# A change to a kernel

A Trainium2 kernel in raw Bass. Each change is traced through the code before it is run; then its result is given, and at the end why.

## The inputs

From the reference program:

~~~python
D_MODEL = 1024
BATCH = 1
SEQ = 512
DEPTH = 2
N_HEADS_A = 8
HEAD_DIM_A = 64
WIDTH_A = N_HEADS_A * HEAD_DIM_A
DILATED_PATTERNS = ((128, 1), (512, 4), (2048, 16))
N_POOL_GROUPS = 4
POOL_WINDOWS = (2, 4, 8, 16)
WIDTH_B = D_MODEL // 2
POOL_GROUP_DIM = WIDTH_B // N_POOL_GROUPS
MIX_WIDTH_EVEN = WIDTH_A + WIDTH_B
IN_WIDTH_EVEN = 3 * WIDTH_A + WIDTH_B
REL_BUCKETS = 32
REL_MAX_DISTANCE = 2048
N_HEADS_C = 4
INNER_C = 2 * D_MODEL
HEAD_DIM_C = INNER_C // N_HEADS_C
CONV_WIDTH = 4
QKV_BLOCK = 4
MLSTM_CHUNK = 64
D_FF = 256 * ((8 * D_MODEL // 3 + 255) // 256)
FFN_RESIDUAL = 0.5
RMS_EPS = 1e-6
N_EVEN = (DEPTH + 1) // 2
N_ODD = DEPTH // 2
kernel_name = 'hybrid_dilated_pool_mlstm_macaron'
~~~

The reference program's inputs, by name, type and shape:

~~~text
x: float32 [1, 512, 1024]
rel_bias: float32 [32, 8]
norm_gains: float32 [2, 3, 1024]
ffn_w_gate: float32 [2, 2, 1024, 2816]
ffn_w_up: float32 [2, 2, 1024, 2816]
ffn_w_down: float32 [2, 2, 2816, 1024]
ev_w_in: float32 [1, 1024, 2048]
ev_q_gain: float32 [1, 64]
ev_k_gain: float32 [1, 64]
ev_pool_w: float32 [1, 4, 128, 128]
ev_pool_scale: float32 [1, 512]
ev_w_out: float32 [1, 1024, 1024]
od_w_in: float32 [1, 1024, 4096]
od_conv_w: float32 [1, 4, 2048]
od_conv_b: float32 [1, 2048]
od_wq: float32 [1, 512, 4, 4]
od_wk: float32 [1, 512, 4, 4]
od_wv: float32 [1, 512, 4, 4]
od_w_gates: float32 [1, 6144, 8]
od_b_gates: float32 [1, 8]
od_skip: float32 [1, 2048]
od_out_gain: float32 [1, 2048]
od_w_out: float32 [1, 2048, 1024]
~~~

## The kernel

This version passes the check below. Parts that the changes do not touch are left out, as marked.

~~~python
import math
from contextlib import ExitStack
import numpy as np
import concourse.bass as bass
from concourse import mybir
F32 = mybir.dt.float32
F32R = mybir.dt.float32r
ACT = mybir.ActivationFunctionType
ALU = mybir.AluOpType
P = 128
T = 512
DM = 1024
# ... lines 13 to 18 left out
EPS = 1e-6
# ... lines 20 to 27 left out
HC = 4
INNER = 2 * DM
CT = INNER // P
HT_ = CT // HC
EC = INNER // HC
TAPS = 4
TT = T // P
Q_FFN = (0, 19, 32, 57)
Q_EIN, Q_EOUT = 13, 17
Q_OIN, Q_OOUT = 45, 53
Q_END = 70
PLAIN = (4, 4, 3, 3)
# ... lines 40 to 45 left out
C_NORM, C_CONV, C_CONVB, C_SKIP, C_GAIN, C_PSC, C_QG, C_KG, C_BG = 0, 48, 112, 128, 144, 160, 164, 165, 166
NPAR = 167
K_ID, K_ONE, K_HS, K_MASK, K_FIX, K_SEL, K_ROW = 0, 128, 256, 384, 416, 480, 516
# ... lines 49 to 54 left out
def shape_constants():
# ... lines 56 to 80 left out
            log_count[z] = math.log(count[z])
    hot[BUCKETS] = (log_count.view(np.uint32) & np.uint32(0xFFFFF000)).view(np.float32)
    hot[BUCKETS + 1] = log_count - hot[BUCKETS]
# ... lines 84 to 100 stand in the diff
    return {item: r for r, item in enumerate(items)}
def trunk(nc, xT, par_d, cst_d, hot_d, relb_d, w3_d, wgr_d, poolw_d, pick_d, gu_d, down_d, down2_d, ein_d, eout_d,
          oin_d, oout_d, skew_d, out_d):
    ctx = ExitStack()
    with ctx:
# ... lines 106 to 110 left out
        RSTD = sb("RSTD", [P, T])
        SQ = sb("SQ", [P, T])
        PAR = sb("PAR", [P, NPAR])
        CST = sb("CST", [P, NCST])
        W3 = sb("W3", [P, 5, CT, 4])
        WP = sb("WP", [P, 2 * CT, 2 * HC])
        EPST = sb("EPST", [P, 1])
        QG = sb("QG", [P, 1])
        ATT = sb("ATT", [P, 3, 4 * HA])
        ACOL = sb("ACOL", [P, TT, HC])
        WPS = sb("WPS", [P, 2 * CT, 4 * HC], F32R)
        SELR = sb("SELR", [P, HC + 1], F32R)
# ... lines 123 to 128 left out
        TB = T * 4
        ring0 = region("ring", 2 * SLOTS * KMAX * P * 4)
        xr0 = region("x_region", 16 * TB)
# ... lines 132 to 134 left out
        def at(name, shape, base, offset, dt=F32):
            return nc.alloc_sbuf_tensor_at(name, shape, dt, offset=base + offset)
# ... lines 137 to 139 left out
        LO = [at(f"LO{s}", [P, KMAX * P], ring0, 2 * s * SB, F32R) for s in range(SLOTS)]
        HI = [at(f"HI{s}", [P, KMAX * P], ring0, (2 * s + 1) * SB, F32R) for s in range(SLOTS)]
        TMP = at("TMP", [P, 8, T], tmp0, 0)
        XH = at("XH", [P, KX, T], xr0, 0, F32R)
        XL = at("XL", [P, KX, T], xr0, 8 * TB, F32R)
        HH = at("HH", [P, 8, T], hr0, 0, F32R)
# ... lines 146 to 151 left out
        SQB = at("SQB", [P, 8, T], e0, 8 * TB)
# ... lines 153 to 161 left out
        WGR = at("WGR", [P, 3, CT, 4, 2 * HC], e0, 29 * TB)
        XM = at("XM", [P, CT, T], e0, 0)
        XC = at("XC", [P, CT, T], e0, CT * TB)
        MEM = at("MEM", [P, 2, T], e0, 2 * CT * TB, F32R)
        GXH = at("GXH", [P, 2, T], tmp0, 2 * TB, F32R)
        GXL = at("GXL", [P, 2, T], tmp0, 4 * TB, F32R)
        BD0 = at("BD0", [P, 3, HT_, P], tmp0, 5 * TB)
        YH = at("YH", [P, CT, T], e0, 0, F32R)
        YL = at("YL", [P, CT, T], e0, CT * TB, F32R)
        SZ = at("SZ", [P, CT, T], hr0, 0)
        Q = at("Q", [P, HT_, T], xr0, 0)
        AM = at("AM", [P, HT_, P], xr0, 4 * TB)
        AM0 = at("AM0", [P, HT_, P], tmp0, 2 * TB)
        PO = [0] + [sum(T - P * i for i in range(j)) for j in range(1, TT + 1)]
        PTL = at("PTL", [P, PO[TT]], xr0, 5 * TB, F32R)
        PTH = at("PTH", [P, PO[TT]], xr0, 8 * TB, F32R)
        VH = at("VH", [P, CT, T], e0, 0, F32R)
# ... lines 179 to 184 stand in the diff
        ASR = at("ASR", [P, 2, 4, T], e0, 8 * TB)
        ASL = at("ASL", [P, 2, 4, T], e0, 8 * TB, F32R)
        ASH = at("ASH", [P, 2, 4, T], e0, 24 * TB, F32R)
        MID = at("MID", [P, 4, TH_], e0, 32 * TB)
        DRAW = at("DRAW", [P, KMAX * P], tmp0, 4 * TB)
        DLO = at("DLO", [P, KMAX * P], tmp0, 4 * TB, F32R)
        DHI = at("DHI", [P, KMAX * P], tmp0, 6 * TB, F32R)
        PAIR = [RING[:, 4 * b * KMAX * P:4 * (b + 1) * KMAX * P] for b in range(2)]
# ... lines 193 to 197 left out
        def par(col):
            return PAR[:, col:col + 1]
        BANKS = ctx.enter_context(nc.psum_tensor("BANKS", [P, 8, T], F32))
        PS = [BANKS[:, b, :] for b in range(8)]
# ... lines 202 to 225 left out
        tap0, conv_step, xc_ready, sz_ready, prep_ready = (
            sem(n) for n in ("tap0", "conv_step", "xc_ready", "sz_ready", "prep_ready"))
        gate_sum, gate_rows, fg_rows, fg_abs, log_rows = (
            sem(n) for n in ("gate_sum", "gate_rows", "fg_rows", "fg_abs", "log_rows"))
        a_rows, m_rows, mem_hi, mem_lo, sel_ready, a_turned, acol_ready = (
            sem(n) for n in ("a_rows", "m_rows", "mem_hi", "mem_lo", "sel_ready", "a_turned", "acol_ready"))
        bd_ready, item_done = sem("bd_ready"), sem("item_done")
        item_read = [sem(f"item_read{b}") for b in range(3)]
        wt_exp, wt_ready = sem("wt_exp"), sem("wt_ready")
        vh_ready, pth_ready, ptl_ready = sem("vh_ready"), sem("pth_ready"), sem("ptl_ready")
        num_done, den_abs, num_sq, ssq_step, tstd_ready, num_read = (
            sem(n) for n in ("num_done", "den_abs", "num_sq", "ssq_step", "tstd_ready", "num_read"))
        y_pre, y_ready, yh_ready, yl_ready = (sem(n) for n in ("y_pre", "y_ready", "yh_ready", "yl_ready"))
# ... lines 239 to 243 left out
        sum_made, sum_hi, sum_lo = sem("sum_made"), sem("sum_hi"), sem("sum_lo")
        late_in = [sem(f"late_in{s}") for s in range(SLOTS)]
        early_in, early_hi, early_lo, early_done, early_half, early_free = (
# ... lines 247 to 253 stand in the diff
        STEPS = [(hp, i) for hp in range(HA // 2) for i in range(TT)]
        NS = len(STEPS)
        V_STEP = {2 * m - 2 + c: (m, c) for m in (1, 2, 3) for c in range(2)}
# ... lines 257 to 260 left out
        ATTN_AT = {4 * hp + 5: hp for hp in range(HA // 2 - 1)}
        ATTN_BANK = (5, 4, 0, 1, 2, 3, 6, 7)
        SPREAD = (4, 0, 5, 1, 6, 2, 7, 3)
        SPREAD_BANK = (4, 5, 6, 7, 5, 4, 6, 7)
        def mix_bank(m):
            return 5 - m % 2
        def read_out(eng, item):
            r = ITEM[item]
            eng.wait_ge(item_read[r % 3], r // 3 + 1)
        def read_through(eng, item):
            for r in range(ITEM[item] - 2, ITEM[item] + 1):
                eng.wait_ge(item_read[r % 3], r // 3 + 1)
# ... lines 273 to 296 left out
        def _(sp):
# ... lines 298 to 304 left out
            def block_ffn(f, q0, after):
# ... lines 306 to 335 left out
                if f == 0:
                    sp.wait_ge(early_done, EARLY)
                    sp.dma_start(RELB[:], relb_d).then_inc(hot_in, 16)
                    sp.dma_start(HOT[:], hot_d).then_inc(hot_in, 16)
                    sp.dma_start(PICK[:], pick_d).then_inc(prep_in, 16)
                    sp.dma_start(POOLW[:], poolw_d).then_inc(prep_in, 16)
                if f == 2:
                    sp.dma_start(WGR[:].rearrange("p a c o n -> p (a c o n)"), wgr_d).then_inc(prep_in, 16)
                for j in range(SLOTS if after is not None else 0):
                    load(q0 + NU // 4 + 2, j, after[j])
            def projection(q0, n, src, after):
                with sp.Fori(1, n) as i:
                    for j in range(SLOTS):
# ... lines 349 to 355 stand in the diff
                sp.dma_start(X[:, 2 * j:2 * j + 2, :], xT[:, 2 * j:2 * j + 2, :]).then_inc(x_in[j], 16)
                if j == 0:
                    sp.dma_start(RAW[0][:], gu_d[0, 0]).then_inc(weights_in[0], 16)
            for j in range(1, SLOTS):
                sp.dma_start(RAW[j][:], gu_d[0, j]).then_inc(weights_in[j], 16)
            sp.dma_start(CST[:], cst_d).then_inc(cst_in, 16)
            sp.dma_start(W3[:], w3_d).then_inc(prep_in, 16)
# ... lines 363 to 394 left out
        def _(pe):
# ... lines 396 to 704 left out
            def odd_mixer():
# ... lines 706 to 708 left out
                def bank(item):
                    r = ITEM[item]
                    if r >= 3:
                        pe.wait_ge(item_read[r % 3], r // 3)
                    return PS[5 + r % 3]
# ... lines 714 to 720 left out
                for u in range(4, 2 * CT):
# ... lines 722 to 734 left out
                    if z == 13:
                        pe.wait_ge(a_rows, 1)
                        for j in range(TT):
                            last = pe.transpose(PS[6][:, HC * j:HC * j + HC], TMP[0:HC, 4, j * P:j * P + P],
                                                ident[0:HC, 0:HC])
                        last.then_inc(a_turned, 1)
# ... lines 741 to 743 left out
                def mean_square(h):
                    ps = bank((h, "ms", 0))
# ... lines 746 to 779 stand in the diff
                    for j in range(TT):
                        pe.wait_ge(ptl_ready, TT * h + j + 1)
                        pth, ptl = PTH[:, PO[j]:PO[j + 1]], PTL[:, PO[j]:PO[j + 1]]
                        keys, end = slice(j * P, j * P + P), j == TT - 1
                        for c in range(HT_):
                            if h and j == 0:
                                pe.wait_ge(num_read, HT_ * (h - 1) + c + 1)
# ... lines 787 to 793 stand in the diff
                            joined(h + 1)
                    last.then_inc(num_done, 1)
                def y_tile_ready(half):
                    return lambda k: pe.wait_ge(yl_ready, 8 * half + k + 1)
                for half in range(2):
# ... lines 799 to 805 stand in the diff
                            if half == 0 and q == 1 and j == 0:
                                pe.wait_ge(num_read, CT)
                            unit(Q_OOUT + 2 * half + q, j, KX, lambda k: YH[:, 8 * half + k, :],
                                 lambda k: YL[:, 8 * half + k, :], bank=OUT_BANKS[j] if first else None,
# ... lines 810 to 819 left out
        def _(act):
            steps = [0]
            def link(ins):
                steps[0] += 1
                ins.then_inc(scalar_step, 1)
                act.wait_ge(scalar_step, steps[0])
# ... lines 826 to 859 left out
            def forms_behind(f, m):
                if m in (2, 4, 6):
                    form_inputs(f, m // 2 - 1)
                if m in (3, 5):
                    form_split(f, m // 2 - 1)
            def block_ffn(f, q0, r, after):
                base = 4 * q0
                def split(n, cols):
                    j = n % SLOTS
                    act.wait_ge(weights_in[j], 16 * ((base + n) // 4 + 1))
                    if LATE[f] == 7 and NU <= n < NU + KX:
                        act.wait_ge(late_in[j], 16 * (2 * (f - 2) + (n - NU) // SLOTS + 1))
                    act.activation(HI[j][:, cols], RAW[j][:, cols], ACT.Copy).then_inc(hi_ready, 1)
# ... lines 873 to 893 left out
                whole, right = slice(0, KMAX * P), slice(4 * P, KMAX * P)
                now, first, late = GAIN_OF[f], PLAIN[f], slice(0, LATE[f] * P)
                if f == 0:
# ... lines 897 to 899 left out
                    split(4, whole)
                    form_inputs(f, 1)
                    form_split(f, 0)
                    silu(0, 1.0)
# ... lines 904 to 914 stand in the diff
                    silu(2, 1.0)
                    h_high(2)
                elif f == 1:
# ... lines 918 to 1032 left out
                def attended(hp):
                    act.wait_ge(pv_done, 8 * hp + 8)
                    act.activation(HH[:, hp, :], PS[6 + hp % 2][:], ACT.Copy).then_inc(attn_hi, 1)
# ... lines 1036 to 1063 left out
            def odd_mixer():
# ... lines 1065 to 1078 left out
                def read(h, name, c, out, **kw):
                    r = ITEM[(h, name, c)]
                    act.wait_ge(item_done, r + 1)
                    ins = act.activation(out, PS[5 + r % 3][:], ACT.Copy, **kw)
                    ins.then_inc(item_read[r % 3], 1)
                    return r
                for lq in range(8):
                    for j in range(SLOTS):
# ... lines 1087 to 1095 left out
                        if c < CT:
                            if c == 13:
                                act.wait_ge(prep_ready, 2)
                            act.activation(XC[:, c, :], XM[:, c, :], ACT.Identity, scale=par(C_CONV + 3 * CT + c),
                                           bias=par(C_CONVB + c)).then_inc(tap0, 1)
# ... lines 1101 to 1106 left out
                        if c == 4:
                            act.wait_ge(prep_ready, 2)
                            act.activation(WPS[:, :, 0:8], WP[:], ACT.Copy).then_inc(wps_hi, 1)
# ... lines 1110 to 1113 left out
                        if c == CT + 14:
                            act.wait_ge(mem_lo, 1)
                            read(0, "A", 0, AM0[:], scale=EC ** -0.5)
                        if c == CT + 12:
                            act.wait_ge(m_rows, 1)
# ... lines 1119 to 1173 stand in the diff
                        residual_tile(Q_OOUT + lq, j, 5 if lq >= 2 else None, 4 * (lq % 2) + j)
                        split_hi(Q_OOUT + lq + 1, j, 8)
# ... lines 1176 to 1182 stand in the diff
            split_hi(0, 0, 8)
            for m in range(KX):
                act.wait_ge(x_in[m // 2], 16)
# ... lines 1186 to 1204 left out
        def _(dve):
            steps = [0]
            def link(ins):
                steps[0] += 1
                ins.then_inc(vector_step, 1)
                dve.wait_ge(vector_step, steps[0])
            def split_lo(q, j, kt):
                dve.wait_ge(hi_ready, 4 * q + j + 1)
                dve.tensor_tensor(LO[j][:, 0:kt * P], RAW[j][:, 0:kt * P], HI[j][:, 0:kt * P].bitcast(F32),
                                  ALU.subtract).then_inc(lo_ready, 1)
            def split_unit(n):
                split_lo(n // SLOTS, n % SLOTS, 8)
            def new_x_tile(r, n):
                m = x_order(r)[n]
                dve.wait_ge(xh_ready, 8 * r + n + 1)
                dve.scalar_tensor_tensor(XL[:, m, :], X[:, m, :], par(C_NORM + 8 * r + m), XH[:, m, :].bitcast(F32),
                                         ALU.mult, ALU.subtract).then_inc(xl_ready, 1)
# ... lines 1222 to 1231 left out
            def residual_add(q, j, n, factor, bank=None):
                m = PAIRED[n]
                dve.wait_ge(unit_done, 4 * q + j + 1)
                dve.scalar_tensor_tensor(X[:, m, :], PS[j if bank is None else bank][:], factor, X[:, m, :], ALU.mult,
                                         ALU.add).then_inc(bank_free, 1)
# ... lines 1237 to 1252 left out
            def forms_behind(f, m):
                if m in (2, 4, 6):
                    form(f, m // 2 - 1)
                if m in (3, 5):
                    form_split(f, m // 2 - 1)
            def block_ffn(f, q0, r, after):
                base = 4 * q0
                def split(n, cols):
                    j = n % SLOTS
                    dve.wait_ge(hi_ready, base + n + 1)
                    dve.tensor_tensor(LO[j][:, cols], RAW[j][:, cols], HI[j][:, cols].bitcast(F32),
                                      ALU.subtract).then_inc(lo_ready, 1)
# ... lines 1265 to 1343 left out
                whole, right = slice(0, KMAX * P), slice(4 * P, KMAX * P)
                now, first, late = GAIN_OF[f], PLAIN[f], slice(0, LATE[f] * P)
                if f == 0:
# ... lines 1347 to 1349 left out
                    split(4, whole)
# ... lines 1351 to 1353 left out
                    up(0)
                    split(5, whole)
# ... lines 1356 to 1365 stand in the diff
                    up(2)
                    sums_first(first)
                elif f == 1:
# ... lines 1369 to 1478 left out
            def even_mixer():
# ... lines 1480 to 1526 left out
                def pooled(m):
# ... lines 1528 to 1531 left out
                    dve.tensor_tensor(X[:, m, :], PS[mix_bank(m)][:], X[:, m, :],
                                      ALU.add).then_inc(bank_free if m % 2 else half_free, 1)
                def attended(hp):
                    dve.wait_ge(attn_hi, hp + 1)
                    dve.tensor_tensor(HL[:, hp, :], PS[6 + hp % 2][:], HH[:, hp, :].bitcast(F32),
                                      ALU.subtract).then_inc(attn_lo, 1)
                dve.wait_ge(skew_in, 16 * HA)
# ... lines 1539 to 1544 stand in the diff
                    if st == 0:
                        for n in range(5, 8):
                            norm_rows(n)
                    if st - 1 in POOL_AT:
                        g = POOL_AT[st - 1]
                        dve.wait_ge(pool_hi, g + 1)
                        dve.scalar_tensor_tensor(HL[:, 4 + g, :], PS[7][:], par(C_PSC + g),
# ... lines 1552 to 1558 stand in the diff
                    if m < 8:
                        if m % 2:
# ... lines 1561 to 1563 left out
                        dve.tensor_tensor(X[:, m, :], PS[ATTN_BANK[m]][:], X[:, m, :],
                                          ALU.add).then_inc(bank_free if m % 2 else half_free, 1)
                    if m:
                        new_x_tile(2, m - 1)
# ... lines 1568 to 1574 left out
            def odd_mixer():
# ... lines 1576 to 1595 left out
                for lq in range(8):
                    for j in range(SLOTS):
# ... lines 1598 to 1607 left out
                        if c == CT + 13:
                            for n in range(2):
                                dve.wait_ge(mem_hi, n + 1)
                                last = dve.tensor_tensor(MEM[32:32 + HC, n, :], TMP[0:HC, 2 + n, :],
                                                         MEM[0:HC, n, :].bitcast(F32), ALU.subtract)
                            last.then_inc(mem_lo, 1)
                            dve.wait_ge(a_turned, 1)
                            dve.tensor_copy(ACOL[:].rearrange("p j h -> p (j h)"),
                                            PS[6][:, 0:TT * HC]).then_inc(acol_ready, 1)
                def item(h, name, c):
                    r = ITEM[(h, name, c)]
# ... lines 1619 to 1697 stand in the diff
            split_lo(0, 0, 8)
            for m in range(KX):
                new_x_tile(0, m)
            for m in range(KX):
                if m in (0, 5):
                    split_lo(0, 1 if m == 0 else 2, 8)
# ... lines 1704 to 1721 left out
        def _(pool):
            steps = [0]
            def link(ins):
                steps[0] += 1
                ins.then_inc(pool_step, 1)
                pool.wait_ge(pool_step, steps[0])
# ... lines 1728 to 1761 left out
            def gate_weights():
                pool.wait_ge(prep_in, 64)
                flat = [CT, 4, 2 * HC]
                for t in range(3):
                    last = pool.tensor_tensor(WGR[:, t], WGR[:, t], W3[:, t].unsqueeze(3).to_broadcast([P] + flat),
# ... lines 1767 to 1769 left out
                for n, t in enumerate((0, 2)):
                    out = WP[:, n * CT:(n + 1) * CT, :]
                    link(pool.tensor_tensor(out, WGR[:, t, :, 0, :], WGR[:, t, :, 1, :], ALU.add))
                    link(pool.tensor_tensor(out, out, WGR[:, t, :, 2, :], ALU.add))
                    pool.tensor_tensor(out, out, WGR[:, t, :, 3, :], ALU.add).then_inc(prep_ready, 1)
            def block_diagonals(h):
                if h:
                    pool.wait_ge(item_done, ITEM[(h - 1, "v", HT_ - 1)] + 1)
                mask = CST[:, K_MASK:K_MASK + 32].unsqueeze(1).unsqueeze(3).to_broadcast([P, HT_, 32, 4])
                for t in range(3):
                    w = W3[:, (3, 4, 2)[t], HT_ * h:HT_ * h + HT_, :].unsqueeze(2).to_broadcast([P, HT_, 32, 4])
# ... lines 1781 to 1797 stand in the diff
            pool.memset(TMP[:, 4, :], 0.0).then_inc(rows_clear, 1)
            for g in range(NG):
# ... lines 1800 to 1809 left out
            pool.memset(MEM[:].bitcast(F32), 0.0)
            pool.wait_ge(wps_hi, 1)
            pool.wait_ge(prep_ready, 2)
            pool.tensor_tensor(WPS[:, :, 8:16], WP[:], WPS[:, :, 0:8].bitcast(F32), ALU.subtract).then_inc(wps_lo, 1)
            for n in range(2 * CT):
                pool.wait_ge(gate_hi, n + 1)
                pool.tensor_tensor(GXL[:, n % 2, :], (XM if n % 2 else XC)[:, n // 2, :],
                                   GXH[:, n % 2, :].bitcast(F32), ALU.subtract).then_inc(gate_lo, 1)
            pool.wait_ge(gate_sum, 2 * CT)
# ... lines 1819 to 1835 stand in the diff
def tiles(w):
    i, o = w.shape
    return w.reshape(i // P, P, o // P, P).transpose(2, 1, 0, 3).reshape(o // P, P, (i // P) * P)
def lay_out(a):
# ... lines 1840 to 1842 left out
    w["gu"] = np.stack([np.stack([tiles(gate[f]), tiles(up[f])], 1).reshape(2 * FT, P, KMAX * P) for f in range(NFFN)])
    w["down"] = np.stack([np.concatenate([tiles(down[f][t * 1024:t * 1024 + 1024]) for t in range(2)])
# ... lines 1845 to 1851 left out
    bias = np.zeros((P, 1), np.float32)
# ... lines 1853 to 1867 left out
def kernel(**inputs):
# ... lines 1869 to 1875 left out
    args = [nc.dram_tensor(n + "_dram", w[n].shape, F32, kind="ExternalInput").ap() for n in names]
    args.append(nc.dram_tensor("skew_dram", (HA, P, BW), F32, kind="Internal").ap())
    args.append(nc.dram_tensor("out_dram", (P, KX, T), F32, kind="ExternalOutput").ap())
# ... lines 1879 to 1882 left out
~~~

## The check

Each version is built for the chip and then run in the instruction-level simulator with its race detector on. The run must end, and the outputs must be finite and agree with the reference within bounds. A version can fail by a data race, a semaphore race, a deadlock, NaN or inf, wrong values, a read of memory that it has not written, or a refusal by the build. The simulator fills memory that was never written with NaN and refuses most reads of bytes that still belong to an earlier tile.

## Change 1, to the kernel above

~~~diff
--- before.py
+++ after.py
@@ -84,17 +84,19 @@
     pick = np.zeros((P, 8 * P), np.float32)
     pick[0:16] = np.concatenate([c[:, K_HS + 16 * m:K_HS + 16 * m + 16].T for m in range(8)], 1)
     return c, hot, pick
+def head_order(h):
+    start = [("q", 0), ("q", 1), ("v", 0), ("q", 2), ("q", 3), ("M", 0), ("v", 1)]
+    if h == 0:
+        middle = [("v", 2), ("v", 3), ("EM", 0), ("s", 0), ("s", 1)]
+    else:
+        middle = [("ms", 0), ("EM", 0), ("v", 2), ("s", 0), ("v", 3), ("s", 1)]
+    return start + middle + [("s", 2), ("s", 3)]
 def core_items():
     items = []
     for h in range(HC):
         if h == 0:
             items.append((0, "A", 0))
-        items += [(h, "q", c) for c in range(HT_)]
-        items += [(h, "v", 0), (h, "v", 1)]
-        if h:
-            items.append((h - 1, "ms", 0))
-        items += [(h, "v", 2), (h, "M", 0), (h, "EM", 0), (h, "v", 3)]
-        items += [(h, "s", j) for j in range(TT)]
+        items += [(h - (name == "ms"), name, c) for name, c in head_order(h)]
         if h + 1 < HC:
             items.append((h + 1, "A", 0))
     items.append((HC - 1, "ms", 0))
@@ -179,6 +181,9 @@
         VL = at("VL", [P, HT_, T], ring0, 6 * SB, F32R)
         BD = at("BD", [P, 3, HT_, P], xr0, 12 * TB)
         SQX = at("SQX", [P, T], xr0, 15 * TB)
+        SQY = at("SQY", [P, T], xr0, 21 * TB // 2)
+        WT2 = at("WT2", [P, 2 * P], xr0, 15 * TB // 2)
+        WT = [TMP[:, 0, :], TMP[:, 1, 0:3 * P], WT2[:], TMP[:, 1, 3 * P:T]]
         BF = at("BF", [P, 4, 4, TH_], e0, 0, F32R)
         BFR = at("BFR", [P, 4, 4, TH_], e0, 16 * TB)
         BFL = at("BFL", [P, 4, 4, TH_], e0, 16 * TB, F32R)
@@ -247,7 +252,7 @@
             sem(n) for n in ("early_in", "early_hi", "early_lo", "early_done", "early_half", "early_free"))
         vector_step, scalar_step, pool_step = sem("vector_step"), sem("scalar_step"), sem("pool_step")
         ITEM = core_items()
-        OUT_BANKS = (4, 6, 7, 5)
+        OUT_BANKS = (6, 7, 4, 5)
         STAGED_AT = {1: range(0, 4), 3: range(4, 8), 4: range(8, 12), 5: range(12, 16)}
         N_EIN, N_EOUT = 4 * Q_EIN, 4 * Q_EOUT
         N_V, N_POOL, N_ATTN = N_EIN + 12, N_EOUT, N_EOUT + 4
@@ -349,7 +354,7 @@
                         load(q0 + i, j, src[i * 4 + j])
                 for j in range(SLOTS):
                     if q0 == Q_OIN and j == 3:
-                        sp.wait_ge(num_done, HC)
+                        sp.wait_ge(num_done, 5 * HC)
                     load(q0 + n, j, after[j])
             sp.dma_start(PAR[:], par_d).then_inc(par_in, 16)
             for j in range(SLOTS):
@@ -746,34 +751,46 @@
                     pe.wait_ge(ssq_step, 3 * h + 3)
                     pe.matmul(ps[:], ones, SQ[:], start=True, stop=True).then_inc(item_done, 1)
                 pe.wait_ge(acol_ready, 1)
+                def query(h, c):
+                    ps = bank((h, "q", c))
+                    pe.matmul(ps[:], (AM if h else AM0)[:, c, :], XC[:, HT_ * h + c, :], start=True,
+                              stop=True).then_inc(item_done, 1)
+                def value(h, c):
+                    ps = bank((h, "v", c))
+                    for j in range(TT):
+                        last = pe.matmul(ps[:, j * P:j * P + P], XM[:, HT_ * h + c, j * P:j * P + P],
+                                         (BD if h else BD0)[:, 2, c, :], start=True, stop=True)
+                    last.then_inc(item_done, 1)
+                def row(h, n, name):
+                    if h == 0 and n == 0:
+                        pe.wait_ge(mem_lo, 1)
+                        pe.wait_ge(sel_ready, 1)
+                    ps = bank((h, name, 0))
+                    pe.matmul(ps[:], SELR[:, h:h + 1].to_broadcast([P, P]), MEM[:, n, :], start=True,
+                              stop=True).then_inc(item_done, 1)
+                def score(h, j):
+                    if j == 0:
+                        read_through(pe, (h, "q", HT_ - 1))
+                    ps = bank((h, "s", j))
+                    for c in range(HT_):
+                        last = pe.matmul(ps[:, 0:T - P * j], XC[:, HT_ * h + c, j * P:j * P + P], Q[:, c, j * P:],
+                                         start=(c == 0), stop=(c == HT_ - 1))
+                    last.then_inc(item_done, 1)
                 for h in range(HC):
                     read_through(pe, (h, "A", 0))
-                    for c in range(HT_):
-                        ps = bank((h, "q", c))
-                        pe.matmul(ps[:], (AM if h else AM0)[:, c, :], XC[:, HT_ * h + c, :], start=True,
-                                  stop=True).then_inc(item_done, 1)
-                    for c in range(HT_):
-                        ps = bank((h, "v", c))
-                        for j in range(TT):
-                            last = pe.matmul(ps[:, j * P:j * P + P], XM[:, HT_ * h + c, j * P:j * P + P],
-                                             (BD if h else BD0)[:, 2, c, :], start=True, stop=True)
-                        last.then_inc(item_done, 1)
-                        if h and c == 1:
+                    for name, c in head_order(h):
+                        if name == "q":
+                            query(h, c)
+                        elif name == "v":
+                            value(h, c)
+                        elif name == "M":
+                            row(h, 0, "M")
+                        elif name == "EM":
+                            row(h, 1, "EM")
+                        elif name == "ms":
                             mean_square(h - 1)
-                        if h == 0 and c == 2:
-                            pe.wait_ge(mem_lo, 1)
-                            pe.wait_ge(sel_ready, 1)
-                        pick = SELR[:, h:h + 1].to_broadcast([P, P])
-                        for n, name in enumerate(("M", "EM")) if c == 2 else ():
-                            ps = bank((h, name, 0))
-                            pe.matmul(ps[:], pick, MEM[:, n, :], start=True, stop=True).then_inc(item_done, 1)
-                    read_through(pe, (h, "q", HT_ - 1))
-                    for j in range(TT):
-                        ps = bank((h, "s", j))
-                        for c in range(HT_):
-                            last = pe.matmul(ps[:, 0:T - P * j], XC[:, HT_ * h + c, j * P:j * P + P], Q[:, c, j * P:],
-                                             start=(c == 0), stop=(c == HT_ - 1))
-                        last.then_inc(item_done, 1)
+                        else:
+                            score(h, c)
                     if h == 0:
                         pe.wait_ge(bank_free, 4 * Q_OOUT + 4)
                     one = SELR[:, HC:HC + 1].to_broadcast([P, P])
@@ -787,7 +804,9 @@
                             vh = VH[:, HT_ * h + c, keys]
                             pe.matmul(PS[c][:, j * P:], vh, pth, start=(j == 0), stop=False)
                             pe.matmul(PS[c][:, j * P:], vh, ptl, start=False, stop=False)
-                            pe.matmul(PS[c][:, j * P:], VL[:, c, keys], pth, start=False, stop=end)
+                            last = pe.matmul(PS[c][:, j * P:], VL[:, c, keys], pth, start=False, stop=end)
+                            if end:
+                                last.then_inc(num_done, 1)
                         pe.matmul(PS[4][:, j * P:], one, pth, start=(j == 0), stop=False)
                         last = pe.matmul(PS[4][:, j * P:], one, ptl, start=False, stop=end)
                         if j == 1 and h + 1 < HC:
@@ -799,7 +818,7 @@
                     for q in range(2):
                         first = half == 0 and q == 0
                         for j in range(SLOTS):
-                            if first and j == 0:
+                            if first and j == 2:
                                 pe.wait_ge(den_abs, HC)
                             if first and j == 3:
                                 read_out(pe, (HC - 1, "ms", 0))
@@ -904,11 +923,11 @@
                     split(5, whole)
                     form_inputs(f, 2)
                     form_split(f, 1)
+                    split(6, whole)
                     h_high(0)
                     silu(1, 1.0)
                     form_inputs(f, 3)
                     form_split(f, 2)
-                    split(6, whole)
                     h_high(1)
                     form_split(f, 3)
                     split(7, whole)
@@ -1119,55 +1138,75 @@
                             link(act.activation(TMP[0:HC, 3, :], TMP[0:HC, 3, :], ACT.Exp, scale=-1.0))
                             for n in range(2):
                                 act.activation(MEM[0:HC, n, :], TMP[0:HC, 2 + n, :], ACT.Copy).then_inc(mem_hi, 1)
-                def finish_y(h, tiles):
-                    for c in tiles:
+                def y_high(h, c):
+                    if h >= 0:
                         act.wait_ge(y_ready, HT_ * h + c + 1)
                         act.activation(YH[:, HT_ * h + c, :], TMP[:, 2 + c, :], ACT.Copy).then_inc(yh_ready, 1)
                 def root(h):
-                    read_out(act, (h, "ms", 0))
-                    act.activation(RSTD[:], RSTD[:], ACT.Sqrt).then_inc(tstd_ready, 1)
+                    if h >= 0:
+                        read_out(act, (h, "ms", 0))
+                        act.activation(RSTD[:], RSTD[:], ACT.Sqrt).then_inc(tstd_ready, 1)
                 def square_numerator(h, c):
-                    if c == 3:
-                        act.wait_ge(ssq_step, 3 * h + 1)
-                    act.activation((SQ[:], SQX[:], TMP[:, 6, :], SQX[:])[c], PS[c][:], ACT.Square).then_inc(num_sq, 1)
+                    if h >= 0:
+                        act.wait_ge(num_done, 5 * h + c + 1)
+                        if c == 3:
+                            act.wait_ge(ssq_step, 3 * h + 1)
+                        act.activation((SQ[:], SQX[:], SQY[:], SQX[:])[c], PS[c][:], ACT.Square).then_inc(num_sq, 1)
+                def denominator(h):
+                    if h >= 0:
+                        act.wait_ge(num_done, 5 * h + 5)
+                        act.activation(RSTD[:], PS[4][:], ACT.Abs).then_inc(den_abs, 1)
+                def value_high(h, c):
+                    r = ITEM[(h, "v", c)]
+                    act.wait_ge(item_done, r + 1)
+                    act.activation(VH[:, HT_ * h + c, :], PS[5 + r % 3][:], ACT.Copy).then_inc(vh_ready, 1)
+                def weight(h, j):
+                    if h:
+                        act.wait_ge(ptl_ready, TT * (h - 1) + j + 1)
+                    act.activation(WT[j], TMP[:, 6, j * P:], ACT.Exp, scale=-1.0,
+                                   bias=ACOL[:, j, h:h + 1]).then_inc(wt_exp, 1)
+                def product_high(h, j):
+                    read_out(act, (h, "s", j))
+                    act.activation(PTH[:, PO[j]:PO[j + 1]], WT[j], ACT.Copy).then_inc(pth_ready, 1)
                 for h in range(HC):
                     for c in range(HT_):
-                        if h:
-                            square_numerator(h - 1, c)
-                        read(h, "q", c, Q[:, c, :])
-                    for c in range(HT_):
-                        r = ITEM[(h, "v", c)]
-                        act.wait_ge(item_done, r + 1)
-                        act.activation(VH[:, HT_ * h + c, :], PS[5 + r % 3][:], ACT.Copy).then_inc(vh_ready, 1)
-                        if c == 2:
-                            read(h, "M", 0, TMP[:, 6, :])
-                            if h:
-                                root(h - 1)
-                    if h >= 2:
-                        finish_y(h - 2, (2, 3))
+                        square_numerator(h - 1, c)
+                    read(h, "q", 0, Q[:, 0, :])
+                    read(h, "q", 1, Q[:, 1, :])
+                    value_high(h, 0)
+                    denominator(h - 1)
+                    read(h, "q", 2, Q[:, 2, :])
+                    read(h, "q", 3, Q[:, 3, :])
+                    read(h, "M", 0, TMP[:, 6, :])
                     read_out(act, (h, "M", 0))
-                    for j in range(TT + 2):
-                        if j >= 2:
-                            read_out(act, (h, "s", j - 2))
-                            act.activation(PTH[:, PO[j - 2]:PO[j - 1]], TMP[:, j % 2, 0:T - P * (j - 2)],
-                                           ACT.Copy).then_inc(pth_ready, 1)
-                        if j == TT or j == TT + 1:
-                            continue
-                        n = TT * h + j
-                        if n >= 2:
-                            act.wait_ge(ptl_ready, n - 1)
-                        act.activation(TMP[:, j % 2, 0:T - P * j], TMP[:, 6, j * P:], ACT.Exp, scale=-1.0,
-                                       bias=ACOL[:, j, h:h + 1]).then_inc(wt_exp, 1)
+                    value_high(h, 1)
+                    y_high(h - 2, 0)
+                    weight(h, 0)
+                    value_high(h, 2)
+                    root(h - 1)
+                    y_high(h - 2, 1)
+                    if h == 0:
+                        value_high(h, 3)
+                    weight(h, 1)
+                    y_high(h - 2, 2)
+                    weight(h, 2)
+                    if h:
+                        value_high(h, 3)
+                    product_high(h, 0)
+                    weight(h, 3)
+                    y_high(h - 2, 3)
+                    for j in range(1, TT):
+                        product_high(h, j)
                     if h + 1 < HC:
                         read(h + 1, "A", 0, AM[:], scale=EC ** -0.5)
-                    if h:
-                        finish_y(h - 1, (0, 1))
-                    act.wait_ge(num_done, h + 1)
-                    act.activation(RSTD[:], PS[4][:], ACT.Abs).then_inc(den_abs, 1)
                 for c in range(HT_):
                     square_numerator(HC - 1, c)
-                finish_y(HC - 2, (2, 3))
+                denominator(HC - 1)
+                y_high(HC - 2, 0)
+                y_high(HC - 2, 1)
                 root(HC - 1)
+                y_high(HC - 2, 2)
+                y_high(HC - 2, 3)
                 split_hi(Q_OOUT, 3, 8)
                 for lq in range(4):
                     for j in range(SLOTS):
@@ -1176,7 +1215,7 @@
                         if lq >= 2:
                             forms_behind(3, 4 * (lq % 2) + j)
                         if lq == 0:
-                            finish_y(HC - 1, (j,))
+                            y_high(HC - 1, j)
             act.wait_ge(small_ready, 1)
             act.activation(ATT[:, 0, 0:1], EPST[:], ACT.Copy)
             act.wait_ge(par_in, 16)
@@ -1356,10 +1395,10 @@
                     form(f, 2)
                     form_split(f, 1)
                     gate(1)
+                    split(6, whole)
                     form(f, 3)
                     form_split(f, 2)
                     up(1)
-                    split(6, whole)
                     form_split(f, 3)
                     split(7, whole)
                     gate(2)
@@ -1539,6 +1578,8 @@
                 for st in range(NS):
                     if st in (2, 4, 6):
                         project(12 + st // 2)
+                    if st == 6:
+                        attended(0)
                     if st - 1 in MIX_AT:
                         pooled(MIX_AT[st - 1])
                     shifted(st)
@@ -1552,7 +1593,7 @@
                                                  HH[:, 4 + g, :].bitcast(F32), ALU.mult,
                                                  ALU.subtract).then_inc(pool_lo, 1)
                     normed(st)
-                    if st in ATTN_AT:
+                    if st in ATTN_AT and st > 5:
                         attended(ATTN_AT[st])
                 attended(3)
                 for m in range(9):
@@ -1619,79 +1660,107 @@
                     dve.wait_ge(item_done, r + 1)
                     return PS[5 + r % 3], item_read[r % 3]
                 def squares(h):
-                    dve.wait_ge(den_abs, h + 1)
-                    link(dve.tensor_tensor(RSTD[:], RSTD[:], TMP[:, 7, :], ALU.max))
-                    link(dve.scalar_tensor_tensor(RSTD[:], RSTD[:], EPS, RSTD[:], ALU.mult, ALU.mult))
-                    for n, other in enumerate((SQX[:], TMP[:, 6, :], SQX[:])):
+                    for n, other in enumerate((SQX[:], SQY[:], SQX[:])):
                         dve.wait_ge(num_sq, 4 * h + n + 2)
                         if n:
                             dve.wait_ge(ssq_step, 3 * h + n)
                         dve.tensor_tensor(SQ[:], SQ[:], other, ALU.add).then_inc(ssq_step, 1)
+                def denominator(h):
+                    dve.wait_ge(den_abs, h + 1)
+                    link(dve.tensor_tensor(RSTD[:], RSTD[:], TMP[:, 7, :], ALU.max))
+                    link(dve.scalar_tensor_tensor(RSTD[:], RSTD[:], EPS, RSTD[:], ALU.mult, ALU.mult))
                 def head_factor(h):
                     ps, read = item(h, "ms", 0)
                     dve.scalar_tensor_tensor(RSTD[:], ps[:], 1.0 / EC, RSTD[:], ALU.mult, ALU.add).then_inc(read, 1)
                 def invert_factor(h):
                     dve.wait_ge(tstd_ready, h + 1)
                     link(dve.reciprocal(RSTD[:], RSTD[:]))
-                def scale_numerator(h):
-                    for c in range(HT_):
-                        if h:
-                            dve.wait_ge(yl_ready, HT_ * (h - 1) + c + 1)
-                        dve.scalar_tensor_tensor(TMP[:, 2 + c, :], PS[c][:], par(C_GAIN + HT_ * h + c), RSTD[:],
-                                                 ALU.mult, ALU.mult).then_inc(num_read, 1)
-                def add_skip(h):
-                    for c in range(HT_):
-                        ch = HT_ * h + c
-                        dve.wait_ge(num_read, ch + 1)
-                        dve.scalar_tensor_tensor(TMP[:, 2 + c, :], XC[:, ch, :], par(C_SKIP + ch), TMP[:, 2 + c, :],
-                                                 ALU.mult, ALU.add).then_inc(y_pre, 1)
-                for h in range(HC):
+                def scale_numerator(h, c):
                     if h:
-                        squares(h - 1)
-                    for c in range(HT_):
-                        ps, read = item(h, "v", c)
-                        dve.wait_ge(vh_ready, HT_ * h + c + 1)
-                        dve.tensor_tensor(VL[:, c, :], ps[:], VH[:, HT_ * h + c, :].bitcast(F32),
-                                          ALU.subtract).then_inc(read, 1)
-                        if h and c == 1:
-                            head_factor(h - 1)
-                        if c == 2:
-                            ps, read = item(h, "EM", 0)
-                            if h == 0:
-                                item(0, "v", 3)
-                            dve.tensor_copy(TMP[:, 7, :], ps[:]).then_inc(read, 1)
-                    if h:
-                        invert_factor(h - 1)
-                    def weighted_lo(j):
-                        dve.wait_ge(pth_ready, TT * h + j + 1)
-                        dve.tensor_tensor(PTL[:, PO[j]:PO[j + 1]], TMP[:, j % 2, 0:T - P * j],
-                                          PTH[:, PO[j]:PO[j + 1]].bitcast(F32), ALU.subtract).then_inc(ptl_ready, 1)
-                    for j in range(TT):
-                        dve.wait_ge(wt_ready, TT * h + j + 1)
-                        ps, read = item(h, "s", j)
-                        weights = TMP[:, j % 2, 0:T - P * j]
-                        dve.tensor_tensor(weights, ps[:, 0:T - P * j], weights, ALU.mult).then_inc(read, 1)
-                        if j:
-                            weighted_lo(j - 1)
-                        if h and j == 1:
-                            scale_numerator(h - 1)
-                    weighted_lo(TT - 1)
-                    if h:
-                        add_skip(h - 1)
+                        dve.wait_ge(yl_ready, HT_ * (h - 1) + c + 1)
+                    dve.scalar_tensor_tensor(TMP[:, 2 + c, :], PS[c][:], par(C_GAIN + HT_ * h + c), RSTD[:],
+                                             ALU.mult, ALU.mult).then_inc(num_read, 1)
+                def add_skip(h, c):
+                    ch = HT_ * h + c
+                    dve.wait_ge(num_read, ch + 1)
+                    dve.scalar_tensor_tensor(TMP[:, 2 + c, :], XC[:, ch, :], par(C_SKIP + ch), TMP[:, 2 + c, :],
+                                             ALU.mult, ALU.add).then_inc(y_pre, 1)
+                def value_low(h, c):
+                    ps, read = item(h, "v", c)
+                    dve.wait_ge(vh_ready, HT_ * h + c + 1)
+                    dve.tensor_tensor(VL[:, c, :], ps[:], VH[:, HT_ * h + c, :].bitcast(F32),
+                                      ALU.subtract).then_inc(read, 1)
+                def row_copy(h):
+                    ps, read = item(h, "EM", 0)
+                    dve.tensor_copy(TMP[:, 7, :], ps[:]).then_inc(read, 1)
+                def weighted(h, j):
+                    dve.wait_ge(wt_ready, TT * h + j + 1)
+                    ps, read = item(h, "s", j)
+                    dve.tensor_tensor(WT[j], ps[:, 0:T - P * j], WT[j], ALU.mult).then_inc(read, 1)
+                def weighted_low(h, j):
+                    dve.wait_ge(pth_ready, TT * h + j + 1)
+                    dve.tensor_tensor(PTL[:, PO[j]:PO[j + 1]], WT[j], PTH[:, PO[j]:PO[j + 1]].bitcast(F32),
+                                      ALU.subtract).then_inc(ptl_ready, 1)
+                for c in range(HT_):
+                    value_low(0, c)
+                row_copy(0)
+                weighted(0, 0)
+                for j in range(1, TT):
+                    weighted_low(0, j - 1)
+                    weighted(0, j)
+                weighted_low(0, TT - 1)
+                for h in range(1, HC):
+                    squares(h - 1)
+                    value_low(h, 0)
+                    denominator(h - 1)
+                    value_low(h, 1)
+                    head_factor(h - 1)
+                    row_copy(h)
+                    value_low(h, 2)
+                    invert_factor(h - 1)
+                    weighted(h, 0)
+                    value_low(h, 3)
+                    scale_numerator(h - 1, 0)
+                    weighted_low(h, 0)
+                    weighted(h, 1)
+                    scale_numerator(h - 1, 1)
+                    scale_numerator(h - 1, 2)
+                    scale_numerator(h - 1, 3)
+                    add_skip(h - 1, 0)
+                    weighted_low(h, 1)
+                    add_skip(h - 1, 1)
+                    weighted(h, 2)
+                    weighted_low(h, 2)
+                    add_skip(h - 1, 2)
+                    weighted(h, 3)
+                    weighted_low(h, 3)
+                    add_skip(h - 1, 3)
                 squares(HC - 1)
+                denominator(HC - 1)
                 head_factor(HC - 1)
+                def out_tile(lq, j):
+                    residual_add(Q_OOUT + lq, j, 4 * (lq % 2) + j, 1.0, OUT_BANKS[j] if lq == 0 else None)
+                    if lq >= 2:
+                        new_x_tile(5, 4 * (lq % 2) + j)
+                    split_lo(Q_OOUT + lq + 1, j, 8)
+                    if lq >= 2:
+                        forms_behind(3, 4 * (lq % 2) + j)
+                residual_add(Q_OOUT, 0, 0, 1.0, OUT_BANKS[0])
                 invert_factor(HC - 1)
-                scale_numerator(HC - 1)
+                for c in range(HT_):
+                    scale_numerator(HC - 1, c)
                 split_lo(Q_OOUT, 3, 8)
-                add_skip(HC - 1)
-                for lq in range(4):
+                split_lo(Q_OOUT + 1, 0, 8)
+                add_skip(HC - 1, 0)
+                add_skip(HC - 1, 1)
+                out_tile(0, 1)
+                add_skip(HC - 1, 2)
+                add_skip(HC - 1, 3)
+                out_tile(0, 2)
+                out_tile(0, 3)
+                for lq in range(1, 4):
                     for j in range(SLOTS):
-                        residual_add(Q_OOUT + lq, j, 4 * (lq % 2) + j, 1.0, OUT_BANKS[j] if lq == 0 else None)
-                        if lq >= 2:
-                            new_x_tile(5, 4 * (lq % 2) + j)
-                        split_lo(Q_OOUT + lq + 1, j, 8)
-                        if lq >= 2:
-                            forms_behind(3, 4 * (lq % 2) + j)
+                        out_tile(lq, j)
             dve.memset(EPST[:], EPS).then_inc(small_ready, 1)
             dve.wait_ge(par_in, 16)
             dve.tensor_scalar(QG[:], par(C_QG), EA ** -0.5, None, ALU.mult).then_inc(bank_free, SLOTS)
@@ -1781,17 +1850,22 @@
                     out = (BD if h else BD0)[:, t].rearrange("p c (g o) -> p c g o", g=32)
                     last = pool.tensor_tensor(out, w, mask, ALU.mult)
                 last.then_inc(bd_ready, 1)
-            def outputs(h):
-                for c in range(HT_):
-                    n = HT_ * h + c
-                    pool.wait_ge(y_pre, n + 1)
-                    pool.wait_ge(sz_ready, n + 1)
-                    pool.tensor_tensor(TMP[:, 2 + c, :], TMP[:, 2 + c, :], SZ[:, n, :], ALU.mult).then_inc(y_ready, 1)
-                for c in range(HT_):
-                    n = HT_ * h + c
-                    pool.wait_ge(yh_ready, n + 1)
-                    pool.tensor_tensor(YL[:, n, :], TMP[:, 2 + c, :], YH[:, n, :].bitcast(F32),
-                                       ALU.subtract).then_inc(yl_ready, 1)
+            def gated(h, c):
+                n = HT_ * h + c
+                if c == 0:
+                    pool.wait_ge(ssq_step, 3 * min(h + 1, HC - 1) + 3)
+                pool.wait_ge(y_pre, n + 1)
+                pool.wait_ge(sz_ready, n + 1)
+                pool.tensor_tensor(TMP[:, 2 + c, :], TMP[:, 2 + c, :], SZ[:, n, :], ALU.mult).then_inc(y_ready, 1)
+            def y_low(h, c):
+                n = HT_ * h + c
+                pool.wait_ge(yh_ready, n + 1)
+                pool.tensor_tensor(YL[:, n, :], TMP[:, 2 + c, :], YH[:, n, :].bitcast(F32),
+                                   ALU.subtract).then_inc(yl_ready, 1)
+            def causal(h, j):
+                pool.wait_ge(wt_exp, TT * h + j + 1)
+                pool.affine_select(WT[j][:, 0:P], WT[j][:, 0:P], pattern=[[1, P]], compare_op=ALU.is_ge, fill=0.0,
+                                   base=0, channel_multiplier=-1).then_inc(wt_ready, 1)
             block_ffn(0, 1)
             pool.memset(U[:, :, 0:PAD], 0.0)
             link(pool.memset(WSUM[:, :, 0:PAD], 0.0))
@@ -1819,17 +1893,19 @@
             pool.memset(TMP[:, 2, :], 0.0).then_inc(mem_clear, 1)
             block_diagonals(0)
             for h in range(HC):
+                for c in range(HT_ if h >= 2 else 0):
+                    gated(h - 2, c)
                 for j in range(TT):
-                    n = TT * h + j
-                    pool.wait_ge(wt_exp, n + 1)
-                    pool.affine_select(TMP[:, j % 2, 0:P], TMP[:, j % 2, 0:P], pattern=[[1, P]],
-                                       compare_op=ALU.is_ge, fill=0.0, base=0,
-                                       channel_multiplier=-1).then_inc(wt_ready, 1)
+                    causal(h, j)
+                    if h >= 2:
+                        y_low(h - 2, j)
                 if h + 1 < HC:
                     block_diagonals(h + 1)
-                if h:
-                    outputs(h - 1)
-            outputs(HC - 1)
+            for h in (HC - 2, HC - 1):
+                for c in range(HT_):
+                    gated(h, c)
+                for c in range(HT_):
+                    y_low(h, c)
             for m in range(KX):
                 square_tile(5, m)
             block_ffn(3, None)
~~~

### Trace

1. Hunks in order.
   - `head_order` and `core_items`: new item order, so new `ITEM` numbers and banks `PS[5 + r % 3]`.
   - Buffers: `SQY`, `WT2` and list `WT` over `xr0` and `TMP`.
   - `OUT_BANKS` becomes (6, 7, 4, 5). SP waits `num_done` for 5*HC.
   - PE: item helpers, `num_done` per numerator bank, `den_abs` wait moved to j == 2.
   - ACT and DVE, FFN 0: `split(6, whole)` moves earlier.
   - ACT core loop, DVE `attended(0)` move, DVE core loop and output tail, Pool `gated`/`y_low`/`causal` are rewritten.

2. Items. Head 0: A 0, q0 1, q1 2, v0 3, q2 4, q3 5, M 6, v1 7, v2 8, v3 9, EM 10, s0..s3 11..14, A(1) 15. Head 1: q0 16, q1 17, v0 18, q2 19, q3 20, M 21, v1 22, ms 23, EM 24, v2 25, s0 26, v3 27, s1 28, s2 29, s3 30, A(2) 31. Head 3 starts at 48 and ends with s3 62; the last ms is 63. PE walks the same `head_order`, so `item_done` equals r + 1. `bank` waits for r - 3 to be read, so increments of one `item_read[b]` by ACT and DVE are ordered through PE.

3. Sizes, TB = 2048 bytes. Q takes 0–4 TB of `xr0`, AM 4–5, PTL 5–7.5 (1280 elements), `WT2` 7.5–8, PTH 8–10.5, `SQY` 10.5–11.5, BD 12–15, SQX 15–16. Nothing overlaps. `WT` has widths 512, 384, 256 and 128, the widths `T - P*j`. The old XH/XL bytes are free: ACT writes `WT2` only after q items, which PE issues and finishes after the projection matmuls.

4. Does head 0 overwrite BD0 too early? BD0 is at `tmp0` + 5 TB, so index 2 is TMP 7 and index 1 is TMP 6. M is now copied to TMP 6 while v1..v3 still read `BD0[:, 2]`, which is TMP 7. `row_copy(0)` writes TMP 7 after `item_done` 11, which includes v3 at 9. The removed `item(0, "v", 3)` wait is covered.

5. Could the new order lock PE, ACT and DVE? Head 1: M 21 needs v0 read; DVE does `value_low(h, 0)` after `squares`, which needs ACT squares only. v2 25 needs v1 read, after DVE `denominator`; ACT gives `den_abs` after `value_high(h, 0)`. s0 26 needs ms 23 read by `head_factor`. v3 27 needs EM 24, s1 needs v2 25, s2 needs s0, s3 needs v3, A(2) needs s1. Each read precedes on DVE anything that waits on the later item.

6. Could Pool close a cycle in head 2 or 3? `gated(h-2, c)` needs `ssq_step` for `squares(h-1)`, early on DVE, and `y_pre` from the previous head. ACT gives `y_high(.,0)`, `weight 0`, `y_high(.,1)`, `weight 1`, `y_high(.,2)`, `weight 2`, `product_high 0`, `weight 3`, `y_high(.,3)`. Pool alternates `causal j` and `y_low j` in that order. `scale_numerator(h-1, 3)` needs `y_low(h-2, 3)`, hence `weight 3`, hence `product_high 0`, hence `weighted(h, 0)`, which DVE issued before. No cycle.

7. Weights. `weight(h, j)` waits `ptl_ready` TT*(h-1)+j+1, so the last DVE reader of `WT[j]` is finished. `causal` waits `wt_exp`, `weighted` waits `wt_ready`, `product_high` waits the item read, `weighted_low` waits `pth_ready`. The same-engine read after write on DVE is thus fenced.

8. V operands. PE has no printed VL wait in PV. For head 1, v0 18 is required by M 21, v1 22 by v2 25, v2 25 by s1 28, v3 27 by s3 30; head 0's v3 9 by s1 12. DVE's read increment follows `vh_ready`, so VH and VL are both complete before PV. Q is covered by `read_through` of q3, residues 18, 19, 20.

9. Numerators. `num_done` is 5h + c + 1 when bank c is final, 5h + 5 when PS[4] is. ACT waits exactly these. `SQX` reuse at c == 3 waits `ssq_step` 3h + 1; `SQY` has one use per head, and the next is behind `root`. RSTD: ACT's Abs for head h waits the end of PV(h), whose start waited `num_read` of head h-1, so the old readers are gone. PS[4] reuse is behind the same `num_read`, which follows `den_abs`. TMP 7: `denominator(h-1)` reads before `row_copy(h)`; its later read is fenced through PE's item waits.

10. Y buffers. YH overlays VH: ACT passed `denominator` of that head before any of its `y_high`. YL overlays XC: `y_low` follows `gated`, which waited `y_pre`. `scale_numerator` waits `yl_ready` of the former head before rewriting TMP 2 + c.

11. Tail. ms 63 is in bank 5, taken by output j == 3 after `read_out`. j == 0 and 1 use banks 6 and 7, last s2 61 and s3 62, read before PV through `ptl_ready`. j == 2 uses PS[4] after `den_abs` HC. Those first units need `yl_ready` up to 8, heads 0 and 1 only. DVE runs `residual_add` j 0, invert, scale, then `split_lo(Q_OOUT + 1, 0, 8)`; ACT's matching `split_hi` precedes `y_high(HC-1, 0)`, so the add that follows is reachable. `add_skip` 1 precedes `out_tile(0, 1)`, 2 and 3 precede `out_tile(0, 2)`, matching ACT's order. `residual_add` stays in order 0..3. The `mean_square(HC - 1)` call is left out.

12. FFN 0. ACT `split(6)` now stands before `h_high(0)` and `silu(1)`. Is HI[2] still being read by unit 2? The SP `load` and its waits are left out. The printed `split(4, whole)` stands before `silu(0)`, with three lines before it left out, and the weight load gate is `weights_in`. The printed lines show no fault, but the release of HI[2] cannot be confirmed. DVE's copy follows `gate(1)`. No ring of waits forms: unit 2 needs neither `h_high(0)` nor `silu(1)` by any printed line.

13. `attended(0)` moves from the end of st 5 to st 6, after `project(15)`. The count stays 4 because `st > 5` excludes only 5, and the order 0, 1, 2, 3 holds. PS[6] next serves hp 2. Whether PE needs `attn_lo` 1 before releasing `project(15)` is in lines left out.

14. The core loop's counts, aliases and order close. The riskiest printed access is the copy of M to TMP 6 during head 0's value items, closed by BD0's index 2 lying in TMP 7. The leftover risk is the moved split and `attended(0)`. The forecast is a pass.

Verdict before the run: it passes the check (chance of passing: 80 in 100).

### Result

The version passed the check. It also gave the right result on a Trainium2 chip.

## Why change 1 passed

A near version deadlocked:

~~~text
DeadlockException: Deadlock detected!
simulate(): machine quiescent with 29 timeline(s) still parked — deadlock:
  core 0 I-11037: parked on SemWait { wait: SyncWait { sync_type: semaphore, id: 116, ant_name: Some("lo_ready"), wait_mode: sem_ge_imm, wait_value: Some(218), wait_reg: None }, receive_overhead_ns: 12 }
  core 0 I-15942: parked on SemWait { wait: SyncWait { sync_type: semaphore, id: 203, ant_name: Some("y_ready"), wait_mode: sem_ge_imm, wait_value: Some(13), wait_reg: None }, receive_overhead_ns: 8 }
[cut]
~~~

From that version to this one:

~~~diff
--- before.py
+++ after.py
@@ -1752,7 +1752,9 @@
                 split_lo(Q_OOUT, 3, 8)
                 split_lo(Q_OOUT + 1, 0, 8)
+                add_skip(HC - 1, 0)
+                add_skip(HC - 1, 1)
                 out_tile(0, 1)
-                for c in range(HT_):
-                    add_skip(HC - 1, c)
+                add_skip(HC - 1, 2)
+                add_skip(HC - 1, 3)
                 out_tile(0, 2)
                 out_tile(0, 3)
~~~

The tightest place is the DVE tail after the last head. ACT's output loop runs `split_hi(Q_OOUT + lq + 1, j, 8)` for each j and, while `lq == 0`, then `y_high(HC - 1, j)`. `y_high(3, 0)` waits `y_ready` for 4 * 3 + 0 + 1 = 13. Pool gives that in `gated(3, 0)`, which waits `ssq_step` 12 and then `y_pre` 13, given by DVE's `add_skip(HC - 1, 0)`.

The near version ran `out_tile(0, 1)` before any `add_skip`. Its `split_lo(Q_OOUT + 1, 1, 8)` waits `hi_ready` for 4 * 54 + 1 + 1 = 218. ACT gives that only after passing `y_high(3, 0)`. So DVE waited on ACT, ACT on Pool and Pool on DVE. The message fits: a waiter for `y_ready` 13, ACT by the code, and a waiter for `lo_ready` 218, likely PE, wanting the split that DVE never made. The printed part does not show the DVE and Pool waits; they follow from the code.

Here `add_skip(HC - 1, 0)` stands before `out_tile(0, 1)`, which breaks the ring. Tile 2 needs `hi_ready` 219, behind `y_high(3, 1)` and `y_pre` 14; tile 3 needs 220, behind `y_pre` 15. Both skips are issued earlier. The rule comes from the code: no in-order queue may wait for something that depends on its own later instruction.

The trace in hindsight. Step 11 decided it. It put `split_hi` before `y_high(HC-1, 0)`, skips 0 and 1 before `out_tile(0, 1)`, and skips 2 and 3 before `out_tile(0, 2)`, "matching ACT's order", though it did not write out the values 13 and 218. One detail of step 11 is false: s2 61 and s3 62 are not both read before PV, because PV starts on the first `ptl_ready` of the head, and `weighted_low(3, 0)` gives that before `weighted(3, 2)` and `weighted(3, 3)` read those banks. The in-loop waits on `ptl_ready` for j 2 and 3 put both reads before the end of PV, so the output units are still safe. Steps 5 and 6 recount correctly for the item ring and the Pool waits. Step 12 rested on left-out lines for the release of HI[2], and step 13 on left-out lines for `attn_lo`. The passing simulator run settles both for that check, and the separate chip run gave the right result.

To carry over. When a kernel's tail interleaves output tiles with the work that feeds other engines, follow for each tile the wait it makes through the other engine's program order, and check that every increment that chain needs is issued earlier on the waiting queue.
